# A change to a kernel

A Trainium2 kernel in raw Bass. Each change is traced through the code before it is run; then its result is given, and at the end why.

## The inputs

From the reference program:

~~~python
D_MODEL = 1024
BATCH = 1
SEQ = 512
DEPTH = 2
CHUNK = 64
N_MIXERS = 2
N_A = (DEPTH + 1) // 2
N_B = DEPTH // 2
D_RNN = D_MODEL
RG_BLOCKS = 4
RG_BW = D_RNN // RG_BLOCKS
CONV_W = 4
RG_C = 8.0
SB_HEADS = 16
SB_HEAD_DIM = D_MODEL // SB_HEADS
Q_BLOCK = 128
D_FF = int(math.ceil(8 * D_MODEL / 3 / 256) * 256)
RMS_EPS = 1e-6
DEPTH_2 = 1
GRID_W = 64
HEAD_DIM = 64
NA_HEADS = 8
NA_KH_MAX = 8
NA_KW = 16
NA_QBLK = 16
NA_BAND = 2 * NA_KW
NA_W = NA_HEADS * HEAD_DIM
GQA_HEADS = 8
GQA_KV_HEADS = 2
GQA_QBLK = 128
ROPE_THETA = 10000.0
GQA_Q_W = GQA_HEADS * HEAD_DIM
GQA_KV_W = GQA_KV_HEADS * HEAD_DIM
MEM_TOKENS = 256
MEM_HEADS = 4
MEM_HEAD_DIM = 128
MEM_W = MEM_HEADS * MEM_HEAD_DIM
N_BRANCH = 3
BRANCH_WIDTH = 512
GATE_W = N_BRANCH * D_MODEL
IN_W = 3 * NA_W + GQA_Q_W + 2 * GQA_KV_W + MEM_W + GATE_W
N_EXPERTS = 16
EC_CAPACITY_FACTOR = 2
D_FF_EXPERT = 1024
LN_EPS = 1e-5
DN_ALPHA = (2 * DEPTH_2) ** 0.25
DN_BETA = (8 * DEPTH_2) ** -0.25
NEG_INF = -1e30
def setup_inputs(seed=0):
    out = dict(first_inputs(seed))
    for name, value in second_inputs(seed + 1).items():
        if name != "x":
            out[name + "_2"] = value
    return out
def setup_inputs(seed=0):
    import zlib
    import numpy as np
    out = dict(_drawn_inputs(seed))
    spreads = {}
    factors = {'norm_mix_g': 2.92,
     'a_b_r': 8.0,
     'a_b_i': 8.0,
     'b_gate_2': 8.0,
     'na_rpb_2': 29.273,
     'gqa_q_gain_2': 8.0,
     'gqa_k_gain_2': 8.0,
     'ln2_b_2': 2.75}
    for name, (base, spread) in spreads.items():
        noise = np.random.default_rng([zlib.crc32(name.encode()), seed]).standard_normal(out[name].shape)
        drawn = base * np.exp(spread * noise) if base else spread * noise
        out[name] = __import__('jax').numpy.asarray(drawn.astype(out[name].dtype))
    for name, factor in factors.items():
        out[name] = (out[name] * factor).astype(out[name].dtype)
    return out
~~~

## The kernel

This version passes the check below. Parts that the changes do not touch are left out, as marked.

~~~python
import math
from collections import namedtuple
from contextlib import ExitStack
import numpy as np
import concourse.bass as bass
from concourse import mybir
F = mybir.dt.float32
R = mybir.dt.float32r
B16 = mybir.dt.bfloat16
ALU = mybir.AluOpType
ACT = mybir.ActivationFunctionType
AX = mybir.AxisListType
T = 512
D = 1024
DC = 8
FF = 2816
FH = 11
# ... lines 18 to 20 left out
NRAW = 6
# ... lines 22 to 27 stand in the diff
NRING = 16
# ... lines 29 to 40 left out
NVEC = _at
# ... lines 42 to 48 left out
NORMS = (("gmix", 0), ("gffn", 0), ("gmix", 8), ("gffn", 8), ("gfin", 0))
# ... lines 50 to 52 left out
class Signal:
    def __init__(self, sem, known, step=1):
        self.sem, self.known, self.step, self.n, self.at = sem, known, step, 0, {}
    def did(self, *event):
        self.n += self.step
        self.at[event] = self.n
        return self.sem, self.step
    def also(self, *event):
        self.at[event] = self.n
    def __call__(self, *event):
        return self.sem, self.known[event] if self.known is not None else 1
Group = namedtuple("Group", "units total n rhs fresh k0")
Part = namedtuple("Part", "u first tiles ends")
class Order:
    def __init__(self):
# ... lines 68 to 74 stand in the diff
        b = self.free.pop(0)
        self.bank[key], self.before[key] = b, self.freed.get(b)
    def release(self, key, signal, *event):
        b = self.bank[key]
        assert b not in self.free
        self.freed[b] = (signal, event)
        self.free.append(b)
    def only(self, *which):
        self.free = list(which)
    def unit(self, name, idx, tiles):
        self.units.append((name, idx, tiles))
        return len(self.units) - 1
    def group(self, key, units, rhs, fresh=False, n=T, k0=0):
        parts = [u if isinstance(u, Part) else Part(self.unit(*u), 0, u[2], True) for u in units]
        self.groups[key] = Group(parts, sum(p.tiles for p in parts), n, rhs, fresh, k0)
        self.claim(*key)
    def tiles(self, key, k0, k1):
        g, k = self.groups[key], 0
# ... lines 93 to 100 stand in the diff
        self.group(key, units, rhs, fresh, n, k0)
        self.tiles(key, 0, self.groups[key].total)
    def lin_steps(self, key, units, rhs, done, fresh=False, n=T, size=4):
        self.group(key, units, rhs, fresh, n)
        total = self.groups[key].total
        for k in range(0, total, size):
            self.tiles(key, k, min(k + size, total))
            if k + size >= total:
                done()
# ... lines 110 to 115 stand in the diff
            next(gen, None)
def finish(gen):
    for _ in gen:
        pass
def rglru_order(o):
    def x(c):
        o.lin(("x", c), [("win", (8 + c,), 8)], "h")
    def x_scaled(c):
        o.add("x_scaled", c)
        o.release(("x", c), "scaled", "x", c)
# ... lines 126 to 132 stand in the diff
        o.add("gates", n, u)
# ... lines 134 to 148 left out
    def out(c, last):
# ... lines 150 to 157 stand in the diff
    halves = [("win", (8, slice(None), slice(4 * i, 4 * i + 4)), 4) for i in range(2)]
    o.group(("x", 0), halves, "h", True)
# ... lines 160 to 272 left out
    o.release(("rs", n), "root", "rs", n)
# ... lines 274 to 301 stand in the diff
            for i in range(3):
# ... lines 303 to 356 left out
        o.freed[b] = ("soft", ("t", DC - 1, b // 3))
    o.only(0, 1, 2, 3, 4, 5, 6, 7)
# ... lines 359 to 377 stand in the diff
            halves()
            o.tiles(key, 1, 8)
        else:
            key = ("out", 1, c, "last")
            o.lin(key, [Part(u, c % 4 // 2, 1, c % 4 == 2)], "o", fresh=c == 0, k0=DC - 1)
# ... lines 383 to 390 stand in the diff
    o.claim("mask2")
# ... lines 392 to 403 left out
        o.bank[key], o.before[key] = b, obank[b]
# ... lines 405 to 410 left out
    def gate(g, d, size=4):
# ... lines 412 to 416 left out
    def branch(g, d, size=4):
# ... lines 418 to 423 left out
    def branches(g, size=4):
# ... lines 425 to 438 left out
        units = [(g, u) for g in groups for u in range(g["n"])]
# ... lines 440 to 460 left out
    def rope(name, tile, size=4):
# ... lines 462 to 489 left out
    for h in range(4):
# ... lines 491 to 496 left out
        o.release(("mk", h), "scaled", "mk", h)
    for t in range(2):
# ... lines 499 to 505 stand in the diff
# ... lines 506 to 636 left out
        o.freed[b] = obank[b]
# ... lines 638 to 646 left out
# ... lines 647 to 653 stand in the diff
def experts_order(o, us):
# ... lines 655 to 781 left out
        for half in range(2):
# ... lines 783 to 855 left out
    for half in range(2):
        for c in range(0, DC, 2):
            o.add("out", half, c)
def whole_order():
# ... lines 860 to 864 left out
# ... lines 865 to 870 stand in the diff
    S = {}
    with ExitStack() as ctx:
        def sb(name, shape, dt=F, cx=None):
            return (cx or ctx).enter_context(nc.sbuf_tensor(name, shape, dt))
        def signal(name, step=1):
            S[name] = Signal(ctx.enter_context(nc.semaphore("s_" + name)), plan[name] if plan is not None else None, step)
            return S[name]
        PS = ctx.enter_context(nc.psum_tensor("PS", [128, 8, 512], F))
        X = sb("X", [128, DC, T])
# ... lines 880 to 885 left out
        SM = sb("SM", [128, 16])
# ... lines 887 to 889 left out
        RS = sb("RS", [128, T], F, dense)
# ... lines 891 to 893 left out
        HH = sb("HH", [128, DC, T], R, dense)
        HL = sb("HL", [128, DC, T], R, dense)
        RAW = [sb(f"RAW{i}", [128, 1024], F, dense) for i in range(NLATE)]
# ... lines 897 to 900 left out
        WH = [sb(f"WH{i}", [128, 1024], R, dense) for i in range(NSPL)]
        WL = [sb(f"WL{i}", [128, 1024], R, dense) for i in range(NSPL)]
        GX = sb("GX", [128, 2, T], F, dense)
        ph = ExitStack()
# ... lines 905 to 917 left out
        WM = sb("WM", [128, T], R, pa)
        pa.close()
# ... lines 920 to 925 stand in the diff
            ML[l] = sb(f"ML{l}", [128, FH, T], R, ph)
# ... lines 927 to 932 stand in the diff
        OL = sb("OL", [128, DC, T], R, ph)
        QK = [sb(f"QK{i}", [128, 3, T], F, ph) for i in range(2)]
# ... lines 935 to 939 left out
        ph = ExitStack()
        YP = [sb(f"YP{i}", [128, 2, 4, T], R, ph) for i in range(2)]
        ACC = sb("ACC", [128, DC, T], F, ph)
# ... lines 943 to 957 left out
        PG = [sb(f"PG{i}", [128, T], F, pg) for i in range(4)]
# ... lines 959 to 961 left out
        NV, BI = [None] * 2, [None] * 2
# ... lines 963 to 973 left out
        GH = sb("GH", [128, DC, T], R, ph)
        GL = sb("GL", [128, DC, T], R, ph)
# ... lines 976 to 999 left out
        late = [sb(f"SL{i}", [128, 2048], F, px) for i in (15, 10, 11)]
# ... lines 1001 to 1010 left out
        SL = early + late + once + x_slots
# ... lines 1012 to 1014 left out
        SD = sb("SD", [128, 3, 4], F, px)
# ... lines 1016 to 1020 left out
        d_raw = [signal(f"d_raw{i}", 16) for i in range(NRAW)]
# ... lines 1022 to 1025 left out
        lin, red, att, tr, ex = (signal(n) for n in ("lin", "red", "att", "tr", "ex"))
        whs, hi, sq, root, gate, soft, prob, turn, silu, yout, xnat, lnx = (signal(n) for n in (
            "whs", "hi", "sq", "root", "gate", "soft", "prob", "turn", "silu", "yout", "xnat", "lnx"))
        wlo, summed, lo, rsv, scaled, conv, xup, turned, stick, smax, masked, gated, roped, route, xs, mul, ln = (
# ... lines 1030 to 1035 stand in the diff
            return C[:, CST[n] + a:CST[n] + a + w]
# ... lines 1037 to 1044 left out
        RQ = {f"q{c}": AF[:, 8 * (c % 2):8 * (c % 2) + 8] for c in range(4)}
        ROPE = {"k": (KS[:, 0, :], KS[:, 1, :])}
        for c in range(4):
            ROPE[f"q{c}"] = YP[1][:, 0, c, :], YP[1][:, 1, c, :]
# ... lines 1049 to 1056 stand in the diff
            return PS[:, o.bank[key], :]
# ... lines 1058 to 1065 left out
        def freed(*key):
            name, event = o.before[key]
            return S[name](*event)
# ... lines 1069 to 1083 left out
        where.update((i, j) for j, i in enumerate(ring))
        issue = ring[:NEARLY] + [SPARE[0][0]] + ring[NEARLY:NEARLY + 2] + [SPARE[1][0], SPARE[2][0]] + ring[NEARLY + 2:]
        turns = [where[i] for i in range(len(SL))]
        for i in range(len(SL), len(loads)):
            while i > spare.get(turns[0], i):
                turns.pop(0)
            where[i] = turns.pop(0)
            turns.append(where[i])
# ... lines 1092 to 1104 stand in the diff
                    src = src.rearrange("c p n -> p c n")
                elif by_k or name == "wout" and isinstance(idx[0], slice):
                    src = src.rearrange("c p a n -> p c a n")
# ... lines 1108 to 1114 stand in the diff
                    e.wait_ge(*lin(*o.last(("br", 0, DC - 1))))
                elif n == 7:
                    e.wait_ge(*lo("g", DC - 1))
# ... lines 1118 to 1142 left out
                else:
                    dst = SL[j][:, :].rearrange("p (e f n) -> p e f n", e=2, f=2)
# ... lines 1145 to 1152 left out
        def pool_program(e):
# ... lines 1154 to 1156 left out
                e.memset(XB[i][:, 0:4], 0.0).then_inc(*pool.did("pad", i))
# ... lines 1158 to 1163 stand in the diff
                    e.tensor_tensor(RI[p][:, 1, :], RI[p][:, 1, :], XC[2 * (n % 2) + p][:, :], ALU.mult).then_inc(
# ... lines 1165 to 1203 left out
                elif kind == "x_turn":
                    tb, = a
                    e.wait_ge(*tr("xt", tb, 1))
                    e.wait_ge(*hi("xh", tb))
                    e.tensor_tensor(XL[:, tb, :], XF[:, tb, :], XH[:, tb, :].bitcast(F), ALU.subtract).then_inc(
                        *xnl.did(tb))
                elif kind == "branch" and a[0] == 1:
# ... lines 1211 to 1220 stand in the diff
                e.wait_ge(*sa(n, c - 1))
                e.tensor_tensor(SA[:, :], SA[:, :], SQ[:, c % 2, :], ALU.add).then_inc(*sa.did(n, c))
        def x_ready(e, n, c):
            if n == 0:
                e.wait_ge(*d_x[c]())
            else:
# ... lines 1227 to 1237 stand in the diff
            e.wait_ge(*smax("m", *key))
            e.activation(P, Sc, ACT.Exp, bias=SM[:, 4 * k + 1:4 * k + 2], scale=scale,
                         accum_out=SM[:, 4 * k + 2:4 * k + 3]).then_inc(*prob.did(*key))
        def act_turn(e, key, dst, n):
            e.wait_ge(*tr(*key))
            e.activation(dst, bank(*key)[:, 0:128 * n].rearrange("p (j q) -> p j q", j=n), ACT.Copy).then_inc(
                *turn.did(*key))
        def act_program(e):
            for c in range(DC):
                e.dma_start(X[:, c, :], I["x"][:, c, :]).then_inc(*d_x[c].did())
            for kind, *a in o.steps:
# ... lines 1249 to 1252 left out
                elif kind == "high":
                    n, c = a
                    name, i = NORMS[n]
# ... lines 1256 to 1266 stand in the diff
                    for c in range(DC):
                        e.activation(S0[:, c, :], X[:, c, :], ACT.Square).then_inc(*sq.did(0, c))
                    e.activation(SM[:, 0:1], vec("eps", 0), ACT.Sqrt).then_inc(*gate.did("lam", 3))
# ... lines 1270 to 1323 left out
                elif kind == "gelu":
                    n, = a
                    for p in range(2):
                        e.wait_ge(*scaled("gt", 2 * n + p))
                        e.activation(GG[p][:, :], GG[p][:, :], ACT.Gelu_apprx_tanh).then_inc(*gate.did("gelu", n, p))
                elif kind == "scan_out":
                    n, *ps = a
                    for p in ps or range(2):
                        e.wait_ge(*conv("y", n, p))
# ... lines 1333 to 1340 stand in the diff
                elif kind == "scores":
                    c, _ = a
# ... lines 1343 to 1539 left out
                elif kind == "out" and a[1] % 4 == 0:
                    half, c = a
                    e.wait_ge(*tr("ot", half, c))
                    for y in range(2):
                        e.activation(X[:, c + y, 256 * half:256 * half + 256], bank("ot", half, c)[:, 256 * y:256 * y + 256],
                                     ACT.Identity, bias=vec("l2b", c + y), scale=vec("l2g", c + y)).then_inc(
                            *lnx.did("out", half, c + y))
                    if half and c == 4:
                        for z in (0, 4):
                            e.wait_ge(*lnx("out", 1, z + 1))
                            e.dma_start(OUT[z:z + 2, :, 256:512].rearrange("c p n -> p c n"), X[:, z:z + 2, 256:512]).then_inc(
# ... lines 1551 to 1559 stand in the diff
        def dve_scaled(e, dst, src, done, event, m=1.0, r=None):
            r = RS[:, 0:T] if r is None else r
            e.wait_ge(*lin(*done))
            if m == 1.0:
                e.tensor_tensor(dst, src, r, ALU.mult).then_inc(*scaled.did(*event))
            else:
                e.scalar_tensor_tensor(out=dst, in0=src, scalar=m, in1=r, op0=ALU.mult, op1=ALU.mult).then_inc(
                    *scaled.did(*event))
# ... lines 1568 to 1580 left out
        def dve_program(e):
            for kind, *a in o.steps:
# ... lines 1583 to 1586 left out
# ... lines 1587 to 1596 stand in the diff
# ... lines 1597 to 1665 left out
                elif kind == "add_x":
# ... lines 1667 to 1669 left out
                    e.wait_ge(*lin(*o.last(key)))
                    if m == 1.0:
                        e.tensor_tensor(X[:, c, :], X[:, c, :], bank(*key), ALU.add).then_inc(*xup.did(*key))
                    else:
                        e.scalar_tensor_tensor(out=X[:, c, :], in0=bank(*key), scalar=m, in1=X[:, c, :], op0=ALU.mult,
# ... lines 1675 to 1687 stand in the diff
# ... lines 1688 to 1955 left out
                    e.tensor_reduce(m4, lg, AX.X, ALU.add).then_inc(*route.did("sum"))
# ... lines 1957 to 1994 left out
                    e.tensor_tensor(PQ[:, :], bank("pos")[:, 0:128], CH[:, :].bitcast(F), ALU.mult).then_inc(
                        *route.did("pq"))
# ... lines 1997 to 2058 left out
                elif kind == "out" and a[1] % 4:
                    half, c = a
                    e.wait_ge(*tr("ot", half, c))
                    for y in range(2):
                        e.tensor_scalar(X[:, c + y, 256 * half:256 * half + 256], bank("ot", half, c)[:, 256 * y:256 * y + 256],
                                        vec("l2g", c + y), vec("l2b", c + y), ALU.mult, ALU.add).then_inc(
                            *ln.did("out", half, c + y))
        def pe_tiles(e, key, k0, k1):
# ... lines 2067 to 2073 stand in the diff
                            e.wait_ge(*wlo("u", u))
                        if k == 0 and o.before[key]:
                            e.wait_ge(*freed(*key))
                        xh, xl = pe_operand(e, g, key, g.k0 + k)
# ... lines 2078 to 2081 left out
                        if t == nt - 1 and ends:
                            m.then_inc(*lin.did("u", u))
                            if k == g.total - 1:
                                lin.also("g", *key)
# ... lines 2086 to 2091 stand in the diff
                    e.wait_ge(*lo("h", {"x": 0, "g": 1 + 2 * key[1], "qkv": 2, "qm": 4}[key[0]], k))
                return HH[:, k, :], HL[:, k, :]
            if g.rhs == "y":
                if g.fresh:
                    e.wait_ge(*lo("y", k))
# ... lines 2097 to 2122 left out
        def pe_program(e):
# ... lines 2124 to 2129 stand in the diff
                        m = e.matmul(bank("warm0"), WM[:, 0:128], WM[:, :], start=True, stop=True)
# ... lines 2131 to 2141 left out
                        *red.did("rs", n))
# ... lines 2143 to 2149 stand in the diff
                            if o.before["ri", n, p, w]:
# ... lines 2151 to 2219 left out
                elif kind == "natural":
# ... lines 2221 to 2225 left out
                    else:
                        _, c, j = key
                        e.wait_ge(*scaled("nv", c))
                        pe_turn(e, key, [NB[:, cb, 128 * hf:128 * hf + 128] for cb in (2 * j, 2 * j + 1) for hf in range(2)])
                elif kind == "mv":
# ... lines 2231 to 2237 stand in the diff
                            mh, ml = (M[:, k, 128 * t:128 * t + 128] for M in (MMH, MML))
# ... lines 2239 to 2345 left out
                elif kind == "residual":
                    for tb in range(4):
                        for h in range(2):
                            if o.before["mix", tb, h]:
                                e.wait_ge(*freed("mix", tb, h))
                            for c in range(4):
                                if tb == 0:
                                    e.wait_ge(*xup("final", 4 * h + c))
                                e.matmul(bank("mix", tb, h)[:, 128 * c:128 * c + 128], rows(tb, h)[:, c, :], ident,
# ... lines 2355 to 2361 stand in the diff
                    for tb in tbs:
                        xh, xl = (G[:, k, 128 * tb:128 * tb + 128] for G in (GH, GL))
# ... lines 2364 to 2614 left out
    half = 32
# ... lines 2616 to 2623 left out
        st = np.clip(col - 8, 0, 48)
# ... lines 2625 to 2635 left out
    vec = np.zeros((128, NVEC), np.float32)
# ... lines 2637 to 2676 left out
        "wg": np.stack([_tiles(w) for w in f["ffn_w_gate"]]),
        "wu": np.stack([_tiles(w) for w in f["ffn_w_up"]]),
        "wd": np.stack([np.stack([_tiles(w[:1408]), _tiles(w[1408:])]) for w in wd]),
        "wqkv": _tiles(f["b_w_qkv"][0]),
        "wbo": _tiles(f["b_w_out"][0]),
# ... lines 2682 to 2705 left out
~~~

## The check

Each version is built for the chip and then run in the instruction-level simulator with its race detector on. The run must end, and the outputs must be finite and agree with the reference within bounds. A version can fail by a data race, a semaphore race, a deadlock, NaN or inf, wrong values, a read of memory that it has not written, or a refusal by the build. The simulator fills memory that was never written with NaN and refuses most reads of bytes that still belong to an earlier tile.

## Change 1, to the kernel above

~~~diff
--- before.py
+++ after.py
@@ -22,6 +22,8 @@
 NLATE = 4
 NSPL = 3
 AHEAD = 2
+HALVES = 2 * NSPL
+W11, T1, T3, W22, W21, T2, T4 = range(7)
 NE = 16
 CAP = 64
 NEARLY = 10
@@ -68,7 +70,7 @@
         self.steps, self.units, self.groups = [], [], {}
         self.bank, self.before = {}, {}
         self.free, self.freed = list(range(8)), {}
-        self.rounded, self.parted = set(), set()
+        self.rounded, self.parted, self.first_unit = set(), set(), {}
     def add(self, *step):
         self.steps.append(step)
     def claim(self, *key):
@@ -93,8 +95,8 @@
         for p in g.units:
             a, b = max(k, k0), min(k + p.tiles, k1)
             if a < b:
-                if a == k and p.first == 0 and p.u + AHEAD not in self.parted:
-                    self.add("split_low" if p.u + AHEAD in self.rounded else "split", p.u + AHEAD)
+                if a == k and p.first == 0:
+                    self.add("ahead", p.u)
                 self.add("mm", key, a, b)
             k += p.tiles
     def lin(self, key, units, rhs, fresh=False, n=T, k0=0):
@@ -110,6 +112,39 @@
             yield
     def last(self, key):
         return "g", *key
+    def size(self, u):
+        return 1 if self.units[u][0] == "st" else 2
+    def settle(self):
+        self.pos, p = [], 0
+        for u in range(len(self.units)):
+            p += p % self.size(u)
+            self.pos.append(p)
+            p += self.size(u)
+        steps, self.steps, v = self.steps, [], AHEAD
+        for s in steps:
+            if s[0] != "ahead":
+                self.steps.append(s)
+                continue
+            while v < len(self.units) and self.pos[v] + self.size(v) <= self.pos[s[1]] + HALVES:
+                self.split(v)
+                v += 1
+    def split(self, u):
+        name, idx, _ = self.units[u]
+        if name != "st":
+            if u not in self.parted:
+                self.add("split_low" if u in self.rounded else "split", u)
+            return
+        l, i, j = idx
+        if i % FH == 0 and j == W11:
+            self.add("sum", l, i, T1)
+            self.add("sum", l, i, T3)
+        self.add("split", u)
+        if j == T1:
+            self.add("sum", l, i, T2)
+        elif j == W21:
+            self.add("sum", l, i, T4)
+        elif j in (T2, T4) and (i + 1) % FH:
+            self.add("sum", l, i + 1, T1 if j == T2 else T3)
 def step(gen, n=1):
     for _ in range(n):
         if gen is not None:
@@ -126,7 +161,7 @@
     def gates(n):
         u = len(o.units)
         o.units.append(("wri", (n,), 8))
-        o.add("split", u + AHEAD)
+        o.add("ahead", u)
         for p in range(2):
             for w in range(2):
                 o.claim("ri", n, p, w)
@@ -150,8 +185,7 @@
         key = ("out", 0, c, "last") if last else ("out", 0, c)
         add_x(o, key, c)
         if last or c > 3:
-            o.add("high", 1, c)
-            o.add("low", 1, c)
+            normal(o, 1, c)
     o.claim("warm0")
     o.add("warm0")
     o.release(("warm0",), "red", "warm0")
@@ -274,28 +308,63 @@
 def add_x(o, key, c, mul=1.0):
     o.add("add_x", key, c, mul)
     o.release(key, "xup", *key)
+def normal(o, n, c):
+    o.add("high", n, c)
+    if n in (1, 3):
+        o.add("differ" if c < 4 else "combine", n, c % 4)
+    o.add("low", n, c)
+    if n in (1, 3) and c > 3:
+        o.add("combine_low", n, c % 4)
 def ffn_order(o, layer, norm):
+    def outputs(i):
+        o.add("outputs", layer, i)
+        for b in "cba":
+            o.release((b, layer, i), "scaled", b, layer, i)
     for half in range(2):
         for f in range(FH):
             i = half * FH + f
-            o.lin(("g", layer, i), [("wg", (layer, i), 8)], "h", fresh=i == 0)
-            o.group(("u", layer, i), [("wu", (layer, i), 8)], "h")
-            k = 6 if layer else 4
-            o.tiles(("u", layer, i), 0, k)
+            u = [o.unit("st", (layer, i, j), 4) for j in range(7)][0]
+            o.first_unit[layer, i] = u
+            three = sorted(o.free[:2]) + o.free[2:3]
+            for b, n in zip("abc", three):
+                o.free.remove(n)
+                o.bank[b, layer, i], o.before[b, layer, i] = n, o.freed.get(n)
+            def product(j, k0=0, k1=4):
+                if k0 == 0:
+                    o.add("ahead", u + j)
+                o.add("product", layer, i, j, k0, k1)
+            product(W11)
             if i == 0:
+                product(T1, 0, 3)
+                product(T3, 0, 3)
+                o.add("first", layer, i)
+                product(W21, 0, 3)
+                for j in (T1, T3, W21):
+                    product(j, 3, 4)
+                product(W22)
+                product(T2)
                 rest(o, norm - 1)
-            o.tiles(("u", layer, i), k, 8)
-            o.add("swiglu", layer, half, f)
-            o.release(("g", layer, i), "scaled", "g", layer, i)
-            o.release(("u", layer, i), "scaled", "u", layer, i)
+            else:
+                if f:
+                    outputs(i - 1)
+                product(T1)
+                o.add("first", layer, i)
+                product(T3)
+                if f:
+                    o.add("swiglu", layer, half, f - 1)
+                product(W22)
+                product(W21)
+                product(T2)
+            product(T4)
+        outputs(i)
+        o.add("swiglu", layer, half, f)
         for c in range(DC):
             key = ("d", layer, half, c)
             o.lin(key, [("wd", (layer, half, c, slice(None), slice(0, 6)), 6),
                         ("wd", (layer, half, c, slice(None), slice(6, 11)), 5)], ("m", layer, half), fresh=c == 0)
             add_x(o, key, c)
             if half == 1:
-                o.add("high", norm, c)
-                o.add("low", norm, c)
+                normal(o, norm, c)
 def sb_order(o):
     def project():
         for c in range(DC):
@@ -359,19 +428,13 @@
     added = []
     def halves():
         while added:
-            c = added.pop(0)
-            o.add("high", 3, c)
-            o.add("low", 3, c)
+            normal(o, 3, added.pop(0))
     for c in range(DC):
         key = ("out", 1, c)
         if c % 4 == 0:
             u = o.unit("wbo", (slice(c, c + 3, 2), slice(None), DC - 1), 2)
         if c == DC - 1:
-            o.group(key, [("wbo", (c,), 8)], "o")
-            u = len(o.units) - 1 + AHEAD
-            o.parted.add(u)
-            o.add("split_high", u)
-            o.tiles(key, 0, 8)
+            o.lin(key, [("wbo", (c,), 8)], "o")
         elif c % 2:
             o.group(key, [("wbo", (c,), 8)], "o")
             o.tiles(key, 0, 1)
@@ -383,8 +446,6 @@
         add_x(o, key, c)
         added.append(c)
     halves()
-    o.add("split_low", u)
-    o.awaited = u
 def mixer2_order(o):
     o.late = len(o.units)
     o.claim("mask")
@@ -499,7 +560,7 @@
         o.claim("mv", t)
     for j in range(4):
         u = o.unit("wmkv", (slice(4, 8), slice(None), slice(2 * j, 2 * j + 2)), 8)
-        o.add("split", u + AHEAD)
+        o.add("ahead", u)
         o.add("mv", j, u)
         if j > 1:
             step(kg, 1)
@@ -647,7 +708,7 @@
     us = []
     for k in range(DC):
         us.append(o.unit("w2o", (slice(None), slice(None), k), 8))
-        o.add("split", us[k] + AHEAD)
+        o.add("ahead", us[k])
         if k < 5:
             o.add("mix", k, us[k], range(4), (0, 1))
     return us
@@ -865,6 +926,7 @@
     us = mixer2_order(o)
     o.n_dense = len(o.units)
     experts_order(o, us)
+    o.settle()
     return o
 def program(nc, I, OUT, plan, stop=None):
     o = whole_order()
@@ -920,6 +982,7 @@
         TA = [sb(f"TA{i}", [128, 3, T], F, ph) for i in range(2)]
         ph.close()
         MH, ML, G1, S1, U1 = [None] * 2, [None] * 2, [None] * 2, [None] * 2, [None] * 2
+        SH, SO = [None] * 2, [None] * 2
         for l in range(2):
             ph = ExitStack()
             MH[l] = sb(f"MH{l}", [128, FH, T], R, ph)
@@ -927,6 +990,8 @@
             G1[l] = sb(f"G1{l}", [128, 2, T], F, ph)
             S1[l] = sb(f"S1{l}", [128, 2, T], F, ph)
             U1[l] = sb(f"U1{l}", [128, 2, T], F, ph)
+            SH[l] = sb(f"SH{l}", [128, 4, 3, 256], R, ph)
+            SO[l] = sb(f"SO{l}", [128, 4, 3, 256], R, ph)
             ph.close()
         ph = ExitStack()
         OH = sb("OH", [128, DC, T], R, ph)
@@ -1030,6 +1095,7 @@
             signal(n) for n in ("wlo", "summed", "lo", "rsv", "scaled", "conv", "xup", "turned", "stick", "smax",
                                 "masked", "gated", "roped", "route", "xs", "mul", "ln"))
         sa, pool, acc, xnl, back = (signal(n) for n in ("sa", "pool", "acc", "xnl", "back"))
+        wsum, differ, comb, kept = (signal(n) for n in ("wsum", "differ", "comb", "kept"))
         def vec(n, i=0):
             return V[:, VEC[n] + i:VEC[n] + i + 1]
         def cst(n, a=0, w=128):
@@ -1049,8 +1115,28 @@
         BEFORE = {"q0": "k", "q1": "q0", "q2": "q1", "q3": "q2"}
         NT = [t[:, :].rearrange("p (j n) -> p j n", n=128) for t in (ST, SA)]
         units, nu = o.units, len(o.units)
-        raw_of = [u % NRAW if u < o.late else (u - o.late) % NLATE for u in range(nu)]
-        user = [max((v for v in range(u) if raw_of[v] == raw_of[u]), default=None) for u in range(nu)]
+        fetch, fetch_of = [], {}
+        for u, (name, idx, nt) in enumerate(units):
+            if u == o.late:
+                late_fetch = len(fetch)
+            if name != "st":
+                fetch_of[u] = len(fetch)
+                fetch.append((u, name, idx, nt, u))
+            elif idx[2] == W11:
+                l, i, _ = idx
+                fetch_of["g", l, i], fetch_of["u", l, i] = len(fetch), len(fetch) + 1
+                fetch.append((("g", l, i), "wg", (l, i), 8, u + T4))
+                fetch.append((("u", l, i), "wu", (l, i), 8, u + T2))
+        raw_of = {f[0]: n % NRAW if n < late_fetch else (n - late_fetch) % NLATE for n, f in enumerate(fetch)}
+        before_in, last_by = [], {}
+        for f in fetch:
+            before_in.append(last_by.get(raw_of[f[0]]))
+            last_by[raw_of[f[0]]] = f[4]
+        held, holder = [], {}
+        for u in range(nu):
+            mine = [(o.pos[u] + x) % HALVES for x in range(o.size(u))]
+            held.append(sorted({holder[h] for h in mine if h in holder}))
+            holder.update((h, u) for h in mine)
         def rows(tb, h):
             return X[:, 4 * h:4 * h + 4, 128 * tb:128 * tb + 128]
         def bank(*key):
@@ -1092,13 +1178,23 @@
             issue.append(i)
         def slot(i):
             return where[i]
+        def split_slot(W, u):
+            h = o.pos[u] % HALVES
+            return W[h // 2][:, 512 * (h % 2):512 * (h % 2) + 512 * o.size(u)]
+        def weights(l, i, which):
+            g, up = (RAW[raw_of[m, l, i]] for m in "gu")
+            return {W11: g[:, 0:512], T2: g[:, 0:512], W21: g[:, 512:1024], T4: g[:, 512:1024], W22: up[:, 512:1024],
+                    T3: up[:, 0:512], T1: GX[:, i % 2, :]}[which]
+        def unscaled(u):
+            name, idx, nt = units[u]
+            return weights(*idx) if name == "st" else RAW[raw_of[u]][:, 0:nt * 128]
         def sp_program(e):
             e.dma_start(V[:, :], I["vec"]).then_inc(*d_vec.did())
-            for u, (name, idx, nt) in enumerate(units):
-                if u == 2:
+            for n, (u, name, idx, nt, _) in enumerate(fetch):
+                if n == 2:
                     e.wait_ge(*d_x[2]())
-                if user[u] is not None:
-                    e.wait_ge(*wlo("u", user[u]))
+                if before_in[n] is not None:
+                    e.wait_ge(*wlo("u", before_in[n]))
                 src = I[name][idx]
                 by_k = name == "wmkv" and len(idx) == 3
                 if name in ("wbo", "w2o") and len(idx) == 3 and isinstance(idx[2], int):
@@ -1108,7 +1204,7 @@
                 dst = RAW[raw_of[u]][:, 0:nt * 128]
                 dst = (dst.rearrange("p (c a b) -> p c a b", c=4, a=2) if by_k or name == "wout" and isinstance(idx[0], slice)
                        else dst.rearrange("p (a b) -> p a b", a=nt))
-                e.dma_start(dst, src).then_inc(*d_raw[raw_of[u]].did(u))
+                e.dma_start(dst, src).then_inc(*d_raw[raw_of[u]].did(*(u if isinstance(u, tuple) else (u,))))
             for n, i in enumerate(issue):
                 j, src = slot(i), loads[i]
                 if n == 0:
@@ -1158,6 +1254,20 @@
             for kind, *a in o.steps:
                 if kind == "high" and a[0]:
                     pool_norm(e, *a)
+                elif kind == "differ":
+                    n, m = a
+                    x_ready(e, n, m)
+                    e.tensor_tensor(S1[n // 2][:, m // 2, 256 * (m % 2):256 * (m % 2) + 256], X[:, m, 256:512], X[:, m, 0:256],
+                                    ALU.subtract).then_inc(*differ.did(n, m))
+                elif kind == "sum":
+                    pool_sum(e, *a)
+                elif kind == "outputs":
+                    l, i = a
+                    G, U = G1[l][:, i % 2, 256:512], U1[l][:, i % 2, :]
+                    e.wait_ge(*scaled("c", l, i))
+                    e.tensor_tensor(G, G, RS[:, 256:512], ALU.mult).then_inc(*pool.did("fg", l, i))
+                    e.wait_ge(*scaled("b", l, i))
+                    e.tensor_tensor(U, U, RS[:, :], ALU.mult).then_inc(*pool.did("fu", l, i))
                 elif kind == "sigmoid" and a[2] == 1:
                     n, p, _ = a
                     e.wait_ge(*gate("ri", n, p, 1))
@@ -1211,10 +1321,27 @@
                     _, d = a
                     e.wait_ge(*gated("br", 1, d))
                     e.tensor_tensor(ACC[:, d, :], ACC[:, d, :], GX[:, d % 2, :], ALU.add).then_inc(*acc.did(1, d))
+        def pool_sum(e, l, i, which):
+            u, W = o.first_unit[l, i], [weights(l, i, w) for w in range(7)]
+            if which == T1:
+                e.wait_ge(*d_raw[raw_of["g", l, i]]("g", l, i))
+                e.wait_ge(*d_raw[raw_of["u", l, i]]("u", l, i))
+                before = (l, i - 2) if i > 1 else (l - 1, 2 * FH + i - 2)
+                if before in o.first_unit:
+                    e.wait_ge(*wlo("u", o.first_unit[before] + T1))
+                e.tensor_tensor(W[T1], W[W11], RAW[raw_of["u", l, i]][:, 0:512], ALU.add).then_inc(*wsum.did(l, i, T1))
+            elif which == T3:
+                e.tensor_tensor(W[T3], RAW[raw_of["u", l, i]][:, 0:512], W[W22], ALU.add).then_inc(*wsum.did(l, i, T3))
+            elif which == T2:
+                e.wait_ge(*wlo("u", u + W11))
+                e.wait_ge(*wsum(l, i, T3))
+                e.tensor_tensor(W[T2], W[T3], W[W11], ALU.add).then_inc(*wsum.did(l, i, T2))
+            else:
+                e.wait_ge(*wlo("u", u + W21))
+                e.wait_ge(*wsum(l, i, T2))
+                e.tensor_tensor(W[T4], W[T2], W[W21], ALU.add).then_inc(*wsum.did(l, i, T4))
         def pool_norm(e, n, c):
             e.wait_ge(*sq(n, c))
-            if (n, c) == (3, 5):
-                e.wait_ge(*wlo("u", o.awaited))
             if c == 0:
                 e.tensor_copy(SA[:, :], SQ[:, 0, :]).then_inc(*sa.did(n, 0))
             else:
@@ -1227,11 +1354,18 @@
                 e.wait_ge(*xup(*((None, ("out", 0, c) if c > 3 else ("out", 0, c, "last"), ("d", 0, 1, c), ("out", 1, c) if c % 2 else ("out", 1, c, "last"),
                                   ("d", 1, 1, c))[n])))
         def act_split(e, u):
-            n = units[u][2] * 128
-            e.wait_ge(*d_raw[raw_of[u]](u))
-            if u >= NSPL:
-                e.wait_ge(*lin("u", u - NSPL))
-            e.activation(WH[u % NSPL][:, 0:n], RAW[raw_of[u]][:, 0:n], ACT.Copy).then_inc(*whs.did("u", u))
+            name, idx, nt = units[u]
+            n = nt * 128
+            if name != "st":
+                e.wait_ge(*d_raw[raw_of[u]](u))
+            elif idx[2] in (W11, W21, W22):
+                m = ("u" if idx[2] == W22 else "g", *idx[:2])
+                e.wait_ge(*d_raw[raw_of[m]](*m))
+            else:
+                e.wait_ge(*wsum(*idx))
+            for v in held[u]:
+                e.wait_ge(*lin("u", v))
+            e.activation(split_slot(WH, u)[:, 0:n], unscaled(u), ACT.Copy).then_inc(*whs.did("u", u))
         def act_softmax(e, key, P, Sc, k, scale, free):
             if free is not None:
                 e.wait_ge(*free)
@@ -1256,11 +1390,29 @@
                     x_ready(e, n, c)
                     if n + c == 0:
                         e.wait_ge(*d_vec())
-                    e.activation(HH[:, c, :], X[:, c, :], ACT.Copy, scale=vec(name, i + c)).then_inc(*hi.did("h", n, c))
+                    w = slice(0, 256 if n in (1, 3) and c < 4 else T)
+                    e.activation(HH[:, c, w], X[:, c, w], ACT.Copy, scale=vec(name, i + c)).then_inc(*hi.did("h", n, c))
                     if n:
                         if c >= 2:
                             e.wait_ge(*sa(n, c - 2))
                         e.activation(SQ[:, c % 2, :], X[:, c, :], ACT.Square).then_inc(*sq.did(n, c))
+                elif kind == "combine":
+                    n, m = a
+                    l, (name, i) = n // 2, NORMS[n]
+                    e.wait_ge(*differ(n, m))
+                    e.activation(SH[l][:, m, 2, :], S1[l][:, m // 2, 256 * (m % 2):256 * (m % 2) + 256], ACT.Copy,
+                                 scale=vec(name, i + m)).then_inc(*hi.did("s3", n, m))
+                    e.wait_ge(*comb("n2", n, m))
+                    e.activation(SH[l][:, m, 0:2, :].rearrange("p a n -> p (a n)"), G1[l][:, m % 2, :], ACT.Copy).then_inc(
+                        *hi.did("n52", n, m))
+                    e.wait_ge(*comb("n3", n, m))
+                    e.activation(HH[:, m, 256:512], U1[l][:, m % 2, 0:256], ACT.Copy).then_inc(*hi.did("n3", n, m))
+                elif kind == "first":
+                    l, i = a
+                    if i == 0:
+                        e.wait_ge(*lo("s", 1 + 2 * l, 3))
+                    e.wait_ge(*lin("u", o.first_unit[l, i] + W11))
+                    e.activation(S1[l][:, i % 2, 0:256], bank("a", l, i)[:, 0:256], ACT.Copy).then_inc(*kept.did(l, i))
                 elif kind == "squares":
                     e.dma_start(C[:, :], I["cst"]).then_inc(*d_cst.did("c"))
                     e.dma_start(WRT[:, :, :], I["wrt"]).then_inc(*d_cst.did())
@@ -1333,8 +1485,10 @@
                         e.activation(YH[:, 2 * n + p, :], TA[p][:, 1, :], ACT.Copy).then_inc(*hi.did("y", 2 * n + p))
                 elif kind == "swiglu":
                     l, half, f = a
-                    z, i = f % 2, half * FH + f
-                    e.wait_ge(*scaled("g", l, i))
+                    i = half * FH + f
+                    z = i % 2
+                    e.wait_ge(*scaled("a", l, i))
+                    e.wait_ge(*pool("fg", l, i))
                     e.activation(S1[l][:, z, :], G1[l][:, z, :], ACT.Silu).then_inc(*silu.did("f", l, i))
                     e.wait_ge(*mul("f", l, i))
                     e.activation(MH[l][:, f, :], U1[l][:, z, :], ACT.Copy).then_inc(*hi.did("m", l, half, f))
@@ -1551,9 +1705,9 @@
                                 *d_end.did(1, z))
         def dve_split(e, u):
             n = units[u][2] * 128
-            wh, wl, raw = WH[u % NSPL][:, 0:n], WL[u % NSPL][:, 0:n], RAW[raw_of[u]][:, 0:n]
+            wh, wl = (split_slot(W, u)[:, 0:n] for W in (WH, WL))
             e.wait_ge(*whs("u", u))
-            e.tensor_tensor(wl, raw, wh.bitcast(F), ALU.subtract).then_inc(*wlo.did("u", u))
+            e.tensor_tensor(wl, unscaled(u), wh.bitcast(F), ALU.subtract).then_inc(*wlo.did("u", u))
         def dve_low(e, dst, src, high, *event):
             e.wait_ge(*hi(*event))
             e.tensor_tensor(dst, src, high.bitcast(F), ALU.subtract).then_inc(*lo.did(*event))
@@ -1587,10 +1741,42 @@
                 elif kind == "low":
                     n, c = a
                     name, i = NORMS[n]
+                    w = slice(0, 256 if n in (1, 3) and c < 4 else T)
                     e.wait_ge(*hi("h", n, c))
-                    e.scalar_tensor_tensor(out=HL[:, c, :], in0=X[:, c, :], scalar=vec(name, i + c),
-                                           in1=HH[:, c, :].bitcast(F), op0=ALU.mult, op1=ALU.subtract).then_inc(
+                    e.scalar_tensor_tensor(out=HL[:, c, w], in0=X[:, c, w], scalar=vec(name, i + c),
+                                           in1=HH[:, c, w].bitcast(F), op0=ALU.mult, op1=ALU.subtract).then_inc(
                         *lo.did("h", n, c))
+                elif kind == "combine":
+                    n, m = a
+                    c, l, (name, i) = m + 4, n // 2, NORMS[n]
+                    gm, gc = vec(name, i + m), vec(name, i + c)
+                    n5, n2 = G1[l][:, m % 2, 0:256], G1[l][:, m % 2, 256:512]
+                    n3, x22 = U1[l][:, m % 2, 0:256], U1[l][:, m % 2, 256:512]
+                    x_ready(e, n, c)
+                    e.tensor_scalar(x22, X[:, c, 256:512], gc, None, ALU.mult).then_inc(*comb.did("x22", n, m))
+                    e.wait_ge(*comb("x22", n, m))
+                    e.scalar_tensor_tensor(out=n5, in0=X[:, m, 256:512], scalar=gm, in1=x22, op0=ALU.mult,
+                                           op1=ALU.subtract).then_inc(*comb.did("n5", n, m))
+                    e.wait_ge(*comb("n5", n, m))
+                    e.scalar_tensor_tensor(out=n2, in0=X[:, m, 0:256], scalar=gm, in1=n5, op0=ALU.mult,
+                                           op1=ALU.subtract).then_inc(*comb.did("n2", n, m))
+                    e.wait_ge(*comb("n2", n, m))
+                    e.scalar_tensor_tensor(out=n3, in0=X[:, c, 0:256], scalar=gc, in1=n2, op0=ALU.mult,
+                                           op1=ALU.subtract).then_inc(*comb.did("n3", n, m))
+                elif kind == "combine_low":
+                    n, m = a
+                    l, (name, i) = n // 2, NORMS[n]
+                    e.wait_ge(*hi("s3", n, m))
+                    e.scalar_tensor_tensor(out=SO[l][:, m, 2, :], in0=S1[l][:, m // 2, 256 * (m % 2):256 * (m % 2) + 256],
+                                           scalar=vec(name, i + m), in1=SH[l][:, m, 2, :].bitcast(F), op0=ALU.mult,
+                                           op1=ALU.subtract).then_inc(*comb.did("s3", n, m))
+                    e.wait_ge(*hi("n52", n, m))
+                    e.tensor_tensor(SO[l][:, m, 0:2, :].rearrange("p a n -> p (a n)"), G1[l][:, m % 2, :],
+                                    SH[l][:, m, 0:2, :].rearrange("p a n -> p (a n)").bitcast(F), ALU.subtract).then_inc(
+                        *comb.did("n52", n, m))
+                    e.wait_ge(*hi("n3", n, m))
+                    e.tensor_tensor(HL[:, m, 256:512], U1[l][:, m % 2, 0:256], HH[:, m, 256:512].bitcast(F),
+                                    ALU.subtract).then_inc(*lo.did("s", n, m))
                 elif kind == "squares":
                     for c in range(1, DC):
                         e.wait_ge(*sq(0, c))
@@ -1675,13 +1861,31 @@
                                                op1=ALU.add).then_inc(*xup.did(*key))
                 elif kind == "swiglu":
                     l, half, f = a
-                    z, i = f % 2, half * FH + f
-                    dve_scaled(e, G1[l][:, z, :], bank("g", l, i), o.last(("g", l, i)), ("g", l, i))
-                    dve_scaled(e, U1[l][:, z, :], bank("u", l, i), o.last(("u", l, i)), ("u", l, i))
-                    e.wait_ge(*scaled("u", l, i))
+                    i = half * FH + f
+                    z = i % 2
+                    e.wait_ge(*pool("fu", l, i))
                     e.wait_ge(*silu("f", l, i))
                     e.tensor_tensor(U1[l][:, z, :], U1[l][:, z, :], S1[l][:, z, :], ALU.mult).then_inc(*mul.did("f", l, i))
                     dve_low(e, ML[l][:, f, :], U1[l][:, z, :], MH[l][:, f, :], "m", l, half, f)
+                elif kind == "outputs":
+                    l, i = a
+                    G, U, P = (t[l][:, i % 2, :] for t in (G1, U1, S1))
+                    a_, b_, c_ = (o.bank[b, l, i] for b in "abc")
+                    two = "p (y n) -> p y n"
+                    e.wait_ge(*kept(l, i))
+                    e.wait_ge(*lin("u", o.first_unit[l, i] + T4))
+                    e.tensor_tensor(U[:, 0:256], PS[:, c_, 0:256], P[:, 0:256], ALU.subtract).then_inc(*comb.did("v", l, i))
+                    e.wait_ge(*comb("v", l, i))
+                    e.tensor_tensor(P.rearrange(two, y=2), PS[:, b_, :].rearrange(two, y=2),
+                                    U[:, 0:256].unsqueeze(1).to_broadcast([128, 2, 256]), ALU.add).then_inc(
+                        *comb.did("yz", l, i))
+                    e.wait_ge(*comb("yz", l, i))
+                    e.tensor_tensor(G[:, 256:512], PS[:, c_, 256:512], P[:, 256:512], ALU.subtract).then_inc(
+                        *scaled.did("c", l, i))
+                    e.tensor_tensor(U.rearrange(two, y=2), PS[:, a_:b_ + 1:b_ - a_, 256:512],
+                                    P[:, 0:256].unsqueeze(1).to_broadcast([128, 2, 256]), ALU.add).then_inc(
+                        *scaled.did("b", l, i))
+                    e.tensor_tensor(G[:, 0:256], PS[:, a_, 0:256], RS[:, 0:256], ALU.mult).then_inc(*scaled.did("a", l, i))
                 elif kind == "sb_consts":
                     e.tensor_copy(IB[:, 0:128], ident).then_inc(*stick.did("ident"))
                     e.tensor_copy(IB[:, 128:256], cst("nmask")).then_inc(*stick.did("consts"))
@@ -2067,7 +2271,7 @@
             g, k = o.groups[key], 0
             out = bank(*key)[:, 0:g.n]
             for u, first, nt, ends in g.units:
-                wh, wl = WH[u % NSPL], WL[u % NSPL]
+                wh, wl = split_slot(WH, u), split_slot(WL, u)
                 for t in range(nt):
                     if k0 <= k < k1:
                         if t == 0:
@@ -2086,6 +2290,32 @@
                         elif k == g.total - 1:
                             m.then_inc(*lin.did("g", *key))
                     k += 1
+        def pe_product(e, l, i, j, k0, k1):
+            n, u = 1 + 2 * l, o.first_unit[l, i] + j
+            b, x = {W11: ("a", 0), W21: ("a", 0), W22: ("a", 1), T1: ("b", 0), T3: ("b", 1), T2: ("c", 0), T4: ("c", 1)}[j]
+            out = bank(b, l, i)[:, 256 * x:256 * x + 256]
+            wh, wl = split_slot(WH, u), split_slot(WL, u)
+            if k0 == 0:
+                e.wait_ge(*wlo("u", u))
+                if j == W21:
+                    e.wait_ge(*kept(l, i))
+                elif j in (W11, T1, T2) and o.before[b, l, i]:
+                    e.wait_ge(*freed(b, l, i))
+            for k in range(k0, k1):
+                if i == 0:
+                    e.wait_ge(*(lo("h", n, k) if j == W11 else lo("h", n, 4 + k) if j in (W21, T4) else lo("s", n, k)))
+                if j in (T1, T2, T3):
+                    s = {T1: 0, T2: 1, T3: 2}[j]
+                    xh, xl = SH[l][:, k, s, :], SO[l][:, k, s, :]
+                else:
+                    c, t = {W11: (k, 0), W22: (k, 256), W21: (4 + k, 0), T4: (4 + k, 256)}[j]
+                    xh, xl = HH[:, c, t:t + 256], HL[:, c, t:t + 256]
+                w = slice(128 * k, 128 * k + 128)
+                e.matmul(out, wh[:, w], xh, start=j in (W11, T1, T2) and k == 0, stop=False, skip_group_check=True)
+                e.matmul(out, wh[:, w], xl, start=False, stop=False, skip_group_check=True)
+                m = e.matmul(out, wl[:, w], xh, start=False, stop=k == 3, skip_group_check=True)
+                if k == 3:
+                    m.then_inc(*lin.did("u", u))
         def pe_operand(e, g, key, k):
             if g.rhs == "h":
                 if g.fresh:
@@ -2124,6 +2354,8 @@
             for kind, *a in o.steps:
                 if kind == "mm":
                     pe_tiles(e, *a)
+                elif kind == "product":
+                    pe_product(e, *a)
                 elif kind == "warm0":
                     e.wait_ge(*pool("warm"))
                     for i in range(NWARM):
@@ -2143,7 +2375,7 @@
                 elif kind == "gates":
                     n, u = a
                     e.wait_ge(*wlo("u", u))
-                    wh, wl = WH[u % NSPL], WL[u % NSPL]
+                    wh, wl = split_slot(WH, u), split_slot(WL, u)
                     for p in range(2):
                         for w in range(2):
                             out = bank("ri", n, p, w)
@@ -2231,7 +2463,7 @@
                     j, u = a
                     e.wait_ge(*wlo("u", u))
                     for k in (2 * j, 2 * j + 1):
-                        wh, wl = (W[u % NSPL][:, :].rearrange("p (c a b) -> p a c b", c=4, a=2)[:, k % 2] for W in (WH, WL))
+                        wh, wl = (split_slot(W, u).rearrange("p (c a b) -> p a c b", c=4, a=2)[:, k % 2] for W in (WH, WL))
                         for t in range(2):
                             if k == 0 and o.before["mv", t]:
                                 e.wait_ge(*freed("mv", t))
@@ -2355,7 +2587,7 @@
                                          start=c == 0, stop=False, is_transpose=True, skip_group_check=True)
                 elif kind == "mix":
                     k, u, tbs, halves = a
-                    wh, wl = WH[u % NSPL], WL[u % NSPL]
+                    wh, wl = split_slot(WH, u), split_slot(WL, u)
                     if tbs[0] == 0:
                         e.wait_ge(*wlo("u", u))
                         e.wait_ge(*lo("g", k))
~~~

### Trace

1. Hunks in order.
- Constants: HALVES = 6, seven product names W11, T1, T3, W22, W21, T2, T4.
- Order: "ahead" steps; `settle`/`split` place weight splits in half slots of WH/WL; "sum" steps.
- `normal`: "differ", "combine", "combine_low" for norms 1 and 3.
- `ffn_order`: seven products over banks a, b, c per i; "first", "outputs", "swiglu".
- sb order: `parted` use and `awaited` removed; also the pool wait for (3, 5).
- Buffers SH, SO, each [128,4,3,256] R per layer; signals wsum, differ, comb, kept.
- SP: `fetch` list, RAW reuse by `before_in`.
- Pool: differ, sum, outputs. ACT: split, combine, first, swiglu. DVE: split, low, combine, outputs, swiglu.
- PE: `pe_product`; `split_slot` replaces WH[u % NSPL].

2. Is the algebra right? Write g1, g2, u1, u2 for weight halves and B11 (chunk m, columns 0:256), B12, B21, B22. `pool_sum` gives T1 = g1+u1, T3 = u1+u2, T2 = T3+g1, T4 = T2+g2. DVE gives n5 = B12−B22, n2 = B11−n5, n3 = B21−n2; differ gives B12−B11. Bank c left minus kept P1 is v = T2·n2 − g1·B11. Then P left = v + T1·n5 and P right = v + T3·(B12−B11). G right = T4·B22 − P right; expanding, B11 and B12 terms leave g1·B12 + g2·B22. U left = u2·n3 + P left leaves u1·B11 + u2·B21. U right = T3·(B12−B11) + P left leaves u1·B12 + u2·B22. G left = W11 + W21 products. The values are right; `sorted(o.free[:2])` keeps b_ > a_, so the strided bank slice names exactly two banks.

3. Do the start flags keep sums? Start is set for W11, T1, T2 at k = 0 only. W22, T3 and T4 follow W11, T1, T2 in their banks, find clear bits and overwrite, as the Trainium skill's PSUM page states for a matmul without `first_mm`. W21 adds to W11. For i = 0 the pieces (0,3) and (3,4) keep that order. Closed.

4. Are RAW halves overwritten safely? T2 overwrites g[0:512] after `wlo("u", u + W11)`, which follows ACT's and DVE's reads. T4 overwrites g[512:1024] after wlo of W21. T3 is written in place over u1 after T1's read in Pool's own order, with no wait between the two. GX[:, i % 2] waits for wlo of T1 of i−2. SP refills g after wlo of T4 and up after wlo of T2; Pool's read of T3 ends before wsum T2, hence before that wlo. Closed by those waits, except T3's write after T1's read, which has none.

5. Do splits deadlock? `ahead` of unit s places v ending at pos[s]+6, so v reuses positions up to pos[s]−1. For i > 0 the products run in unit order, so the holders were issued. For i = 0, ahead(W21) places positions u+8 and u+9, held by T3 and W22, and PE issues W22 later. ACT then waits for lin of W22. PE before that needs kept (the "first" step precedes), wlo of W21 and W22 (both among the initial six positions), and `lo` events from earlier steps. No cycle. The shared wbo unit makes an ACT wait of the same shape at c = 1 and c = 5; PE reaches c = 2 or 6 without needing that split, as far as the printed lines go.

6. Are sums issued before the splits that need them? Split T1 of i adds sum T2; split W21 adds sum T4; splits T2 and T4 add T1 and T3 of i+1; i = 0 and 11 get T1 and T3 at W11. Each precedes its split. Closed.

7. Scratch S1, G1, U1: combine(m+2) reuses row m % 2 only after combine_low(m) waited on `hi("n52")` and `hi("n3")`. First at i = 0 waits `lo("s", n, 3)`. For i = 3, row 1 was last read by mul of i = 1, which ACT awaited in swiglu at i = 2. In outputs, v, yz and their readers are chained by comb waits. Pool's fg and fu are awaited by ACT and DVE. The differ writes may alias buffers of the earlier phase; those declarations are partly left out, so nothing is decided there.

8. Space: SH and SO add 24576 bytes per partition to an FFN phase of 57344 (MH and ML 45056, G1, S1, U1 12288). Other phases share that region and the total cannot be formed. Matmul operands SH, SO, HH and HL are R tensors written by ACT or DVE, so they are legal.

9. Bank releases: a, b and c are released by scaled events of their last DVE readers; outputs waits `kept`, so ACT's read of a is included. Next users W11, T1 and T2 wait `freed`. Closed across different i.

10. Within one i, who touches bank a? W11 writes columns 0:256. ACT's first then reads `bank("a", l, i)[:, 0:256]` after lin of W11 and increments kept. W21 writes 0:256 and W22 writes 256:512 of the same bank. The guard is
`if j == W21:` / `e.wait_ge(*kept(l, i))`.
For i = 0 the order is W21 then W22, so PE has already waited kept before W22. For i = 1 the order is W11, outputs(0), T1, first, T3, W22, W21: W22 is issued before the only kept wait.

11. Does another wait order W22 behind first at i = 1? W22 waits only `wlo("u", u)` for u+3. That split was placed by ahead of T2 of i = 0 (position five earlier), before first of i = 1 on ACT. T3 waits wlo of u+2, placed earlier still. T1's freed wait on bank b concerns an older event. Nothing carries kept. PE therefore may write bank a columns 256:512 while ACT reads columns 0:256, on all four quadrants.

12. How likely is an overlap? T1 and T3 put 24 matmuls of 256 columns between W11 and W22. ACT first has split T4, which waits lin of W11 and wsum T4. Usually ACT is done in time; a late Pool or DVE can push it into W22. The columns are disjoint, so an address-only detector would not see it. The Trainium skill's PSUM page says that two engines on one bank × quadrant collide even at disjoint columns, and asks for guarding by bank, not by address.

13. Remaining places: split_slot in gates, mv and mix uses 1024-wide aligned slots; d_raw, comb, kept and wsum each have one kind of producer. The (3,5) pool wait guarded no printed buffer.

14. The one fault shown is the unguarded W22 write into bank a beside ACT's read, from i = 1 on, in both layers. It is certainly unordered, though the overlap in time depends on ACT's lag. Algebra, slots and waits elsewhere hold. Forecast: a PSUM bank conflict, with a sizeable chance that the version passes. Forecast: a PSUM bank conflict, with a sizeable chance that the margin of T1 and T3 lets the version pass.

Verdict before the run: it fails with a data race (chance of passing: 47 in 100).

### Result

The version deadlocked.

~~~text
DeadlockException: Deadlock detected!
simulate(): machine quiescent with 11 timeline(s) still parked — deadlock:
  Core 0: ACT waits for PE, PE waits for ACT.
  Core 0: ACT is stuck at I-2379 (Activation, kernel.py:1368): s_lin (Sem141) is 46 and must be >= 47. PE I-9736 (Matmult, kernel.py:2316) would add 1, but comes 12 instructions after I-9721, where PE is stuck; 500 more instructions would add to it.
  Core 0: PE is stuck at I-9721 (EventSemaphore, just before kernel.py:2314): s_kept (Sem183) is 0 and must be >= 1. ACT I-2382 (Activation, kernel.py:1415) would add 1, but comes 2 instructions after I-2379, where ACT is stuck; 43 more instructions would add to it.
  Core 0: DVE is stuck at I-5549 (TensorTensor, kernel.py:1710): s_whs (Sem146) is 37 and must be >= 38. ACT I-2379 (Activation, kernel.py:1368) would add 1, but ACT is stuck at it; 484 more instructions would add to it.
  Core 0: SP is stuck at I-125 (DMACopy, kernel.py:1207): s_wlo (Sem158) is 37 and must be >= 44. DVE I-5549 (TensorTensor, kernel.py:1710) would add 1, but DVE is 
~~~

## Trying a fix

ACT I-2379, a weight split, needs `s_lin` 47 but sees 46; PE I-9721 waits for `s_kept` 1. For i = 0, `ahead` of T3 precedes "first". It places the split of position u+7, whose half slot T1 holds, so ACT waits for T1's `lin`. That comes with `product(j, 3, 4)`, after W21, and W21 waits for `kept`, which the "first" behind ACT's split would give. The change's i = 0 order set this off. DVE waits for `whs` 38 behind ACT; SP's line is cut. "First" must precede T3's `ahead`; there ACT has only waited for T1's `ahead`, whose slot W11 has left. Moving T1's last piece instead would lose the interleaving. Step 10's missing `kept` wait on W22 is the neighbouring slip and is mended too.

~~~diff
--- before.py
+++ after.py
@@ -337,6 +337,6 @@
             if i == 0:
                 product(T1, 0, 3)
+                o.add("first", layer, i)
                 product(T3, 0, 3)
-                o.add("first", layer, i)
                 product(W21, 0, 3)
                 for j in (T1, T3, W21):
@@ -2298,5 +2298,5 @@
             if k0 == 0:
                 e.wait_ge(*wlo("u", u))
-                if j == W21:
+                if j in (W21, W22):
                     e.wait_ge(*kept(l, i))
                 elif j in (W11, T1, T2) and o.before[b, l, i]:
~~~

ACT now copies after T1's `ahead`, needing only W11's `lin` and earlier `lo` events, so W21 can pass and T1 can end. The later splits of u+7, u+8 and u+9 wait for T1, T3 and W22, which PE reaches without them. W22's new wait follows "first" in both orders, and no split ahead of "first" waits for a `lin` behind that wait, so it closes no cycle. No space is added. A race or wrong value in left-out phases that the deadlock hid is the main risk. Chance of passing: 64 in 100.

The patched version passed the check.

The run confirms that the cycle at i = 0 is gone; the patched version was not run on a chip. Moving "first" cures the deadlock without touching the seven products. The `kept` wait on W22 adds order for i > 0, giving up an overlap of W22 with ACT's copy; no run tested that hunk alone, so the race it guards against is argued from the code. The printed lines show no other place to mend.

## Why change 1 failed

A wait may count only on work that can finish without a later step of the waiting engine. The rule comes from each engine taking its own steps in order. Before the change, `act_split` of unit s + `AHEAD` waited for `lin` of s + 2 − `NSPL`, that is s − 1, a unit before the one that PE was about to run, and the FFN's groups had no `kept` wait between their parts. A chip would hang too: these are the program's own semaphore waits, and the Trainium skill's PSUM page gives ScalarE a strict FIFO queue and matmuls program order.

The trace in hindsight. Step 5 went wrong: "PE before that needs kept (the "first" step precedes)". It traced only ahead(W21) for i = 0, and took the place of "first" ahead of W21 in the step list to mean that ACT reaches it. The earlier ahead(T3) was never run by hand. "No cycle" was therefore false, and so was step 14's "Algebra, slots and waits elsewhere hold"; the forecast of a data race named the wrong failure.

Steps 10 and 11 found a real gap: from i = 1 on, W22 precedes the only `kept` wait, leaving bank a unordered between PE and ACT. The failing run did not reach it, since the deadlock comes at i = 0. The patched version does not have it: `if j in (W21, W22):` guards it.

To carry over. When weight splits are queued ahead on an in-order engine and a product is split into parts, list for each ahead step whose slot it reuses, and check that the holder's last part does not lie behind a wait on a later step of that same engine.
